# Last decode unit of the attention phase moved and given a different value buffer, direct staging of the mixed activations, and new PSUM tags for the output projection

A Trainium2 kernel in Tile, reviewed for correctness before it was run.

## The reference

~~~python
import math
import jax, jax.numpy as jnp
from jax import lax
import numpy as np
D_MODEL = 1024
BATCH = 1
SEQ = 1024
DEPTH = 1
DEC_BATCH = 1
DEC_SEQ = 64
PAST_LEN = 1024
CHUNK = 64
Q_BLOCK = 128
HEAD_DIM = 64
DIFF_HEADS = 4
SB_HEADS = 8
DIFF_WIDTH = DIFF_HEADS * 2 * HEAD_DIM
SB_WIDTH = SB_HEADS * HEAD_DIM
MIX_WIDTH = DIFF_WIDTH + SB_WIDTH
IN_WIDTH = 3 * MIX_WIDTH
D_FF = 4 * D_MODEL
EPS = 1e-6
NEG = -1e30
kernel_name = 'hymba_diff_stickbreaking_streaming_step'
def rmsnorm(x, g):
    xf = x.astype(jnp.float32)
    y = xf * lax.rsqrt(jnp.mean(xf * xf, axis=-1, keepdims=True) + EPS)
    return (y * g.astype(jnp.float32)).astype(x.dtype)
def alibi_slopes():
    return jnp.asarray(2.0 ** (-8.0 * np.arange(1, DIFF_HEADS + 1) / DIFF_HEADS), dtype=jnp.float32)
def lambda_init(layer):
    return 0.8 - 0.6 * math.exp(-0.3 * layer)
def modulate(c, w_ada, b_ada):
    m = jax.nn.silu(c) @ w_ada + b_ada
    return jnp.split(m[:, None, :], 6, axis=-1)
def split_proj(u):
    b, t, _ = u.shape
    cuts = [DIFF_WIDTH, 2 * DIFF_WIDTH, 3 * DIFF_WIDTH, 3 * DIFF_WIDTH + SB_WIDTH, 3 * DIFF_WIDTH + 2 * SB_WIDTH]
    qd, kd, vd, qs, ks, vs = jnp.split(u, cuts, axis=-1)
    qd = qd.reshape(b, t, DIFF_HEADS, 2, HEAD_DIM)
    kd = kd.reshape(b, t, DIFF_HEADS, 2 * HEAD_DIM)
    vd = vd.reshape(b, t, DIFF_HEADS, 2 * HEAD_DIM)
    qs = qs.reshape(b, t, SB_HEADS, HEAD_DIM)
    ks = ks.reshape(b, t, SB_HEADS, HEAD_DIM)
    vs = vs.reshape(b, t, SB_HEADS, HEAD_DIM)
    return qd, kd, vd, qs, ks, vs
def mix_queries(qd, qs, q_pos, kd, vd, ks, vs, k_pos, lam, subln_g, lam_init):
    f32 = jnp.float32
    b, tk = kd.shape[0], kd.shape[1]
    tq = qd.shape[1]
    scale = HEAD_DIM ** -0.5
    kd2 = kd.reshape(b, tk, DIFF_HEADS, 2, HEAD_DIM)
    s = jnp.einsum('bqhmd,bkhmd->bhmqk', qd.astype(f32), kd2.astype(f32)) * scale
    dist = jnp.abs(q_pos[:, None] - k_pos[None, :]).astype(f32)
    s = s - alibi_slopes()[None, :, None, None, None] * dist
    visible = (k_pos[None, :] // CHUNK) <= (q_pos[:, None] // CHUNK)
    p = jax.nn.softmax(jnp.where(visible, s, NEG), axis=-1)
    a = p[:, :, 0] - lam * p[:, :, 1]
    od = jnp.einsum('bhqk,bkhe->bqhe', a, vd.astype(f32))
    od = rmsnorm(od, subln_g) * (1.0 - lam_init)
    z = jnp.einsum('bqhd,bkhd->bhqk', qs.astype(f32), ks.astype(f32)) * scale
    earlier = k_pos[None, :] < q_pos[:, None]
    log_keep = jnp.where(earlier, jax.nn.log_sigmoid(-z), 0.0)
    between = lax.cumsum(log_keep, axis=3, reverse=True) - log_keep
    w = jnp.where(earlier, jnp.exp(jax.nn.log_sigmoid(z) + between), 0.0)
    osb = jnp.einsum('bhqk,bkhd->bqhd', w, vs.astype(f32))
    return jnp.concatenate([od.reshape(b, tq, DIFF_WIDTH), osb.reshape(b, tq, SB_WIDTH)], axis=-1)
def prompt_mix(qd, kd, vd, qs, ks, vs, lam, subln_g, lam_init):
    b, s = qd.shape[0], qd.shape[1]
    nblk = s // Q_BLOCK
    k_pos = jnp.arange(s)
    qd_blocks = qd.reshape(b, nblk, Q_BLOCK, DIFF_HEADS, 2, HEAD_DIM).swapaxes(0, 1)
    qs_blocks = qs.reshape(b, nblk, Q_BLOCK, SB_HEADS, HEAD_DIM).swapaxes(0, 1)
    def blk(args):
        i, qd_b, qs_b = args
        q_pos = i * Q_BLOCK + jnp.arange(Q_BLOCK)
        return mix_queries(qd_b, qs_b, q_pos, kd, vd, ks, vs, k_pos, lam, subln_g, lam_init)
    out = lax.map(blk, (jnp.arange(nblk), qd_blocks, qs_blocks))
    return out.swapaxes(0, 1).reshape(b, s, MIX_WIDTH)
def sample_mix(qd, kd, vd, qs, ks, vs, ck_d, cv_d, ck_s, cv_s, lam, subln_g, lam_init):
    past, t = ck_d.shape[1], qd.shape[1]
    q_pos = past + jnp.arange(t)
    k_pos = jnp.arange(past + t)
    kd_all = jnp.concatenate([ck_d.astype(kd.dtype), kd], axis=1)
    vd_all = jnp.concatenate([cv_d.astype(vd.dtype), vd], axis=1)
    ks_all = jnp.concatenate([ck_s.astype(ks.dtype), ks], axis=1)
    vs_all = jnp.concatenate([cv_s.astype(vs.dtype), vs], axis=1)
    return mix_queries(qd, qs, q_pos, kd_all, vd_all, ks_all, vs_all, k_pos, lam, subln_g, lam_init)
def pre(x, g, shift, scale):
    return rmsnorm(x, g) * (1.0 + scale) + shift
def post_add(x, y, g, gate):
    return x + gate * rmsnorm(y, g)
def ffn(h, w_up, w_down):
    return jnp.square(jax.nn.relu(h @ w_up)) @ w_down
def setup_inputs(seed: int = 0) -> dict:
    key = jax.random.key(seed)
    ks = jax.random.split(key, 24)
    f32 = jnp.float32
    nrm = lambda k, shape, s: jax.random.normal(k, shape, f32) * s
    gain = lambda k, shape: 1.0 + 0.1 * jax.random.normal(k, shape, f32)
    return {
        'x_prompt': nrm(ks[0], (BATCH, SEQ, D_MODEL), 1.0),
        'x_sample': nrm(ks[1], (DEC_BATCH, DEC_SEQ, D_MODEL), 1.0),
        'c_prompt': nrm(ks[2], (BATCH, D_MODEL), 1.0),
        'c_sample': nrm(ks[3], (DEC_BATCH, D_MODEL), 1.0),
        'cache_diff_k': nrm(ks[4], (DEPTH, DEC_BATCH, PAST_LEN, DIFF_HEADS, 2 * HEAD_DIM), 1.0),
        'cache_diff_v': nrm(ks[5], (DEPTH, DEC_BATCH, PAST_LEN, DIFF_HEADS, 2 * HEAD_DIM), 1.0),
        'cache_sb_k': nrm(ks[6], (DEPTH, DEC_BATCH, PAST_LEN, SB_HEADS, HEAD_DIM), 1.0),
        'cache_sb_v': nrm(ks[7], (DEPTH, DEC_BATCH, PAST_LEN, SB_HEADS, HEAD_DIM), 1.0),
        'w_ada': nrm(ks[8], (DEPTH, D_MODEL, 6 * D_MODEL), 0.2 * D_MODEL ** -0.5),
        'b_ada': nrm(ks[9], (DEPTH, 6 * D_MODEL), 0.02),
        'g_pre_mix': gain(ks[10], (DEPTH, D_MODEL)),
        'g_post_mix': gain(ks[11], (DEPTH, D_MODEL)),
        'w_in': nrm(ks[12], (DEPTH, D_MODEL, IN_WIDTH), D_MODEL ** -0.5),
        'lambda_q1': nrm(ks[13], (DEPTH, HEAD_DIM), 0.1),
        'lambda_k1': nrm(ks[14], (DEPTH, HEAD_DIM), 0.1),
        'lambda_q2': nrm(ks[15], (DEPTH, HEAD_DIM), 0.1),
        'lambda_k2': nrm(ks[16], (DEPTH, HEAD_DIM), 0.1),
        'diff_subln_g': gain(ks[17], (DEPTH, 2 * HEAD_DIM)),
        'w_out': nrm(ks[18], (DEPTH, MIX_WIDTH, D_MODEL), MIX_WIDTH ** -0.5),
        'g_pre_ffn': gain(ks[19], (DEPTH, D_MODEL)),
        'g_post_ffn': gain(ks[20], (DEPTH, D_MODEL)),
        'w_up': nrm(ks[21], (DEPTH, D_MODEL, D_FF), D_MODEL ** -0.5),
        'w_down': nrm(ks[22], (DEPTH, D_FF, D_MODEL), D_FF ** -0.5),
    }
def reference(x_prompt, x_sample, c_prompt, c_sample, cache_diff_k, cache_diff_v, cache_sb_k, cache_sb_v,
              w_ada, b_ada, g_pre_mix, g_post_mix, w_in, lambda_q1, lambda_k1, lambda_q2, lambda_k2,
              diff_subln_g, w_out, g_pre_ffn, g_post_ffn, w_up, w_down):
    hp, hs = x_prompt, x_sample
    dkp, dvp, skp, svp, dks, dvs, sks, svs = [], [], [], [], [], [], [], []
    for l in range(DEPTH):
        lam_init = lambda_init(l)
        f32 = jnp.float32
        lam = (jnp.exp(jnp.sum(lambda_q1[l].astype(f32) * lambda_k1[l].astype(f32)))
               - jnp.exp(jnp.sum(lambda_q2[l].astype(f32) * lambda_k2[l].astype(f32))) + lam_init)
        sh1p, sc1p, ga1p, sh2p, sc2p, ga2p = modulate(c_prompt, w_ada[l], b_ada[l])
        sh1s, sc1s, ga1s, sh2s, sc2s, ga2s = modulate(c_sample, w_ada[l], b_ada[l])
        qd, kd, vd, qs, ks_, vs = split_proj(pre(hp, g_pre_mix[l], sh1p, sc1p) @ w_in[l])
        mix_p = prompt_mix(qd, kd, vd, qs, ks_, vs, lam, diff_subln_g[l], lam_init).astype(hp.dtype)
        hp = post_add(hp, mix_p @ w_out[l], g_post_mix[l], ga1p)
        hp = post_add(hp, ffn(pre(hp, g_pre_ffn[l], sh2p, sc2p), w_up[l], w_down[l]), g_post_ffn[l], ga2p)
        dkp.append(kd); dvp.append(vd); skp.append(ks_); svp.append(vs)
        qd, kd, vd, qs, ks_, vs = split_proj(pre(hs, g_pre_mix[l], sh1s, sc1s) @ w_in[l])
        mix_s = sample_mix(qd, kd, vd, qs, ks_, vs, cache_diff_k[l], cache_diff_v[l], cache_sb_k[l], cache_sb_v[l],
                           lam, diff_subln_g[l], lam_init).astype(hs.dtype)
        hs = post_add(hs, mix_s @ w_out[l], g_post_mix[l], ga1s)
        hs = post_add(hs, ffn(pre(hs, g_pre_ffn[l], sh2s, sc2s), w_up[l], w_down[l]), g_post_ffn[l], ga2s)
        dks.append(kd); dvs.append(vd); sks.append(ks_); svs.append(vs)
    diff_k_prompt = jnp.stack(dkp)
    diff_v_prompt = jnp.stack(dvp)
    sb_k_prompt = jnp.stack(skp)
    sb_v_prompt = jnp.stack(svp)
    diff_k_sample = jnp.stack(dks)
    diff_v_sample = jnp.stack(dvs)
    sb_k_sample = jnp.stack(sks)
    sb_v_sample = jnp.stack(svs)
    return (hp, hs, diff_k_prompt, diff_v_prompt, sb_k_prompt, sb_v_prompt,
            diff_k_sample, diff_v_sample, sb_k_sample, sb_v_sample)
_drawn_inputs = setup_inputs
def setup_inputs(seed=0):
    import zlib
    import numpy as np
    out = dict(_drawn_inputs(seed))
    spreads = {}
    factors = {'cache_sb_k': 8.0,
     'cache_sb_v': 5.734,
     'g_post_mix': 4.371,
     'lambda_q1': 8.0,
     'lambda_k1': 8.0,
     'lambda_q2': 8.0,
     'lambda_k2': 8.0,
     'diff_subln_g': 5.767,
     'g_pre_ffn': 3.845,
     'g_post_ffn': 4.733}
    for name, (base, spread) in spreads.items():
        noise = np.random.default_rng([zlib.crc32(name.encode()), seed]).standard_normal(out[name].shape)
        drawn = base * np.exp(spread * noise) if base else spread * noise
        out[name] = __import__('jax').numpy.asarray(drawn.astype(out[name].dtype))
    for name, factor in factors.items():
        out[name] = (out[name] * factor).astype(out[name].dtype)
    return out
~~~

## The kernel before

This version passed the check below.

Parts that the change does not touch are left out, as marked.

~~~python
from contextlib import ExitStack
from itertools import chain
import numpy as np
import concourse.bass as bass
import concourse.tile as tile
from concourse import mybir
from concourse.masks import make_identity
F32 = mybir.dt.float32
F32R = mybir.dt.float32r
BF16 = mybir.dt.bfloat16
AF = mybir.ActivationFunctionType
ALU = mybir.AluOpType
P = 128
D = 1024
KT = D // P
TP = 1024
TS = 64
PAST = 1024
DFF = 4096
EPS = 1e-6
LAM_INIT = 0.2
BIG = 1e30
GRP = ((0, 384), (384, 384), (768, 320))
NTT = 9
def fr(ap):
    return ap.bitcast(F32)
def build(tc, I, O):
    nc = tc.nc
    ctx = ExitStack()
    sb = ctx.enter_context(tc.tile_pool(name="sb", bufs=1))
    pp = ctx.enter_context(tc.tile_pool(name="pp", bufs=2, space=bass.MemoryType.PSUM))
    dr = ctx.enter_context(tc.tile_pool(name="dr", bufs=1, space=bass.MemoryType.DRAM))
    at = tc.tile_pool(name="at", bufs=1)
    atp = at.__enter__()
    BUFS = dict(h=5, hs=1, w=6, raw=3, qk=10, v=2, s=11)
    def big(name, tag, shape, dt=F32R):
        return sb.tile(shape, dt, tag=tag, name=name, bufs=BUFS[tag])
    def small(shape, name, tag, dt=F32, bufs=2):
        return sb.tile(shape, dt, tag=tag, name=name, bufs=bufs)
    def brief(shape, name, tag, dt=F32, bufs=2):
        return atp.tile(shape, dt, tag=tag, name=name, bufs=bufs)
    def bank(name, tag):
        return pp.tile([P, 512], F32, tag=tag, name=name)
    load = nc.sync.dma_start
    mm = nc.tensor.matmul
    def split(src, hi, lo, eh=None, el=None):
        (eh or nc.scalar.copy)(hi, src)
        (el or nc.vector).tensor_tensor(lo, src, fr(hi), ALU.subtract)
    def halves(name, n=2):
        return [big(f"{name}_{i}", "s", [P, 512], F32) for i in range(n)]
    ident = sb.tile([P, P], F32, name="ident")
    make_identity(nc, ident)
    mhalf = sb.tile([P, 1], F32, name="mhalf")
# ... lines 54 to 105 left out
    sel = sb.tile([P, 2], F32, name="sel")
# ... lines 107 to 130 left out
    sc = sb.tile([P, KT, 32], F32, name="sc")
    nc.gpsimd.memset(sc, 0.0)
    sg = sb.tile([P, KT, 2], F32, name="sg")
    nc.scalar.activation(sg, cv, AF.Sigmoid)
    nc.vector.tensor_tensor(sc[:, :, 0:2], sg, cv, ALU.mult)
    colT = sb.tile([P, 24], F32, name="colT")
    colE = brief([P, 24], "colE", "ms", bufs=1)
    gsub = sb.tile([P, 1], F32, name="gsub")
# ... lines 139 to 144 left out
    gD = dr.tile([2, 2, D], F32, name="gD")
# ... lines 146 to 164 left out
    def modulation(first, cols, name):
        A, B = (sb.tile([P, KT, 2], F32, name=x + name) for x in "AB")
        def gen():
            for q in range(4):
                ks = slice(2 * q, 2 * q + 2)
                for part in range(2):
# ... lines 171 to 173 left out
                    R = big("R" + nm, "s", [P, 512], F32)[:, :256]
# ... lines 175 to 183 left out
    def gate_rows(first, gpost, name, slot, tags):
        for q in range(4):
            cols = slice(256 * q, 256 * q + 256)
            ps = yield from ada_rows(first + 256 * q, f"{name}{q}")
            R, G = (sb.tile([P, 512], F32, tag=t, name=f"{x}{name}{q}", bufs=BUFS.get(t, 2)) for x, t in zip("RG", tags))
# ... lines 189 to 199 left out
    def gate(name, slot, tag):
        GG = big("G" + name, tag, [P, 2, 1024], F32)
# ... lines 202 to 248 left out
    PW = {}
    hT = group_tiles("h1")
    A1, B1 = (sb.tile([P, KT, 2], F32, name=n) for n in ("A1", "B1"))
    def columns(ps, q):
        R = big(f"Rm{q}", "s", [P, 512], F32)
# ... lines 254 to 281 left out
    PS = [bank(f"p0{i}", tag) for i, tag in enumerate(("tr", "qk", "pv"))]
# ... lines 283 to 288 left out
    for i in range(3):
        PW[0, i] = big(f"w{i}0h", "w", [P, KT, P]), big(f"w{i}0l", "w", [P, KT, P])
    def first_weights(half, up=False):
        ks = slice(4 * half, 4 * half + 4)
        for i in range(3):
            c = unit_cols(0)[i]
            if up:
                load(w0[i][:, ks], w_in[:, ks, c : c + P])
                continue
            split(w0[i][:, ks], *(t[:, ks] for t in PW[0, i]), el=nc.vector)
    for q in range(4):
        for part, half in ((0, 0), (0, 1), (1, 0), (1, 1)):
# ... lines 301 to 305 left out
    for q in range(4):
        if q < 2:
            first_weights(q)
        for k in (2 * q, 2 * q + 1):
            px[k] = block_T(0, k, ("tr", "qk", "pv")[k % 3])
        ps = bank(f"pam{q}", "pj")
        for part in range(2):
            drain(ada_rows(D * part + 256 * q, f"m{q}{part}", ps[:, 256 * part : 256 * part + 256], pend))
        def work(ps=ps, q=q):
            columns(ps, q)
            for k in (2 * q, 2 * q + 1):
                block_mod(px[k], 0, k, None, k % 2 == 1)
        pend.append(work)
        if q == 3:
            pend.pop()()
# ... lines 321 to 326 left out
    lam4 = small([P, 4, 64], "lam4", "ah")
    for i, n in enumerate(("lambda_q1", "lambda_k1", "lambda_q2", "lambda_k2")):
        load(lam4[:, i, :], I[n][0].partition_broadcast(P))
    nlam = sb.tile([P, 1], F32, name="nlam")
    lsum = sb.tile([P, 2], F32, name="lsum")
# ... lines 332 to 334 left out
    nc.scalar.activation(lsum, lsum, AF.Exp)
    nc.vector.tensor_tensor(nlam, lsum[:, 1:2], lsum[:, 0:1], ALU.subtract)
    nc.vector.tensor_scalar(nlam, nlam, -LAM_INIT, None, ALU.add)
    sgn = sb.tile([P, 1], F32, name="sgn")
    nc.vector.memset(sgn, 1.0)
    nc.vector.tensor_copy(sgn[64:128], nlam[64:128])
    mixD = dr.tile([KT, P, TP + TS], F32, name="mixD")
    xD = dr.tile([NTT, P, D], F32, name="xD")
    smD = dr.tile([8, P, 2, TS], F32, name="smD")
    smV = dr.tile([8, TS, P], F32, name="smV")
    bd = atp.tile([P, 2, P], F32R, name="bd")
    for i in range(2):
        nc.scalar.copy(bd[:, i, :], zero)
    QZ = [sb.tile([P, 2 * P], F32R, name=f"qz{m}") for m in range(2)]
# ... lines 349 to 351 left out
    def pad_queries(u, m, t):
        r = slice(64 * m, 64 * m + 64)
        nc.gpsimd.tensor_copy(QZ[m][r], fr(U[u]["Q"][m][r, P * t : P * t + 2 * P]))
    def family(u):
        return (0, u * P) if u < 4 else (1, (u - 4) * P)
# ... lines 357 to 360 left out
    def natural(f, u, g, out, name):
        fam, uc = family(u)
        c0, n = GRP[g]
        nt = 3 if g < 2 else 2
        pt = bank("pn" + name, "pv")
        for i in range(nt):
            nc.tensor.transpose(pt[:, i * P : (i + 1) * P], f[:, i * P : (i + 1) * P], ident)
# ... lines 368 to 377 left out
    U = [dict() for _ in range(8)]
    vlast = sb.tile([P, 1], F32, name="vlast")
    def proj_q(u, g, wq):
        c0, n = GRP[g]
        qs = -0.125 if u < 4 else 0.125
        if g == 0:
            U[u]["Q"] = [big(f"Q{u}{m}", "qk", [P, TP]) for m in range(2)]
        Q = U[u]["Q"]
        if u + g:
            ps = bank(f"pq{u}{g}", "pj")
            yield from dense_T(ps, wq, hT, g)
        else:
            ps = PS[0]
        w = min(n, TP - c0)
        for m in range(2):
            r, o = slice(64 * m, 64 * m + 64), slice(64 - 64 * m, 128 - 64 * m)
            nc.scalar.mul(Q[m][r, c0 : c0 + w], ps[r, :w], qs)
            nc.vector.scalar_tensor_tensor(Q[m][o, c0 : c0 + w], ps[r, :w], qs, fr(Q[m][r, c0 : c0 + w]), ALU.mult, ALU.subtract)
        if g == 2:
            qsm = brief([P, TS], f"qsm{u}", "ms", bufs=1)
            nc.scalar.mul(qsm, ps[:, 256:320], qs)
            load(smD[u, :, 0, :], qsm)
    def proj_k(u, g, wk):
        c0, n = GRP[g]
        if g == 0:
            U[u]["Kd"] = [big(f"K{u}{m}", "qk", [P, TP]) for m in range(2)]
            U[u]["Kl"] = big(f"Kl{u}", "qk", [P, TP])
        Kd, Kl = U[u]["Kd"], U[u]["Kl"]
        if u + g:
            ps = bank(f"pk{u}{g}", "pj")
            yield from dense_T(ps, wk, hT, g)
        else:
            ps = PS[1]
        w = min(n, TP - c0)
        cols = slice(c0, c0 + w)
        kf = small([P, 384], f"kf{u}{g}", "kf", bufs=2)
        nc.scalar.copy(kf[:, :n], ps[:, :n])
        for m in range(2):
            r, o = slice(64 * m, 64 * m + 64), slice(64 - 64 * m, 128 - 64 * m)
            nc.scalar.copy(Kd[m][r, cols], ps[r, :w])
            nc.scalar.copy(Kd[m][o, cols], ps[r, :w])
            nc.vector.tensor_tensor(Kl[r, cols], ps[r, :w], fr(Kd[m][r, cols]), ALU.subtract)
        if g == 2:
            load(smD[u, :, 1, :], kf[:, 256:320])
        natural(kf, u, g, kout, f"k{u}{g}")
        yield 0.33
    def proj_v(u, g, wv):
        c0, n = GRP[g]
        if g == 0:
            U[u]["V"] = big(f"V{u}", "v", [P, 8, 2, P])
        V = U[u]["V"]
        if u + g:
            ps = bank(f"pv{u}{g}", "pj")
            yield from dense_T(ps, wv, hT, g)
        else:
# ... lines 433 to 436 left out
        if u >= 4:
            df = small([P, 384], f"df{u}{g}", "kf", bufs=2)
            if g == 0:
                nc.gpsimd.tensor_copy(df[:, 0:1], vf[:, 0:1])
            else:
                nc.gpsimd.tensor_tensor(df[:, 0:1], vf[:, 0:1], vlast, ALU.subtract)
            nc.gpsimd.tensor_tensor(df[:, 1:w], vf[:, 1:w], vf[:, 0 : w - 1], ALU.subtract)
            if g < 2:
                nc.gpsimd.tensor_copy(vlast, vf[:, w - 1 : w])
        ptv, o = natural(vf, u, g, vout, f"v{u}{g}")
        if g == 2:
            load(smV[u], o[:TS, 2])
        ms = slice(3 * g, min(3 * g + 3, 8))
        if u >= 4:
            yield 0.33
            pt = bank(f"pdv{u}{g}", "pj")
            for i in range(ms.stop - ms.start):
                nc.tensor.transpose(pt[:, i * P : (i + 1) * P], df[:, i * P : (i + 1) * P], ident)
# ... lines 455 to 458 left out
        else:
            q4 = V.rearrange("p m a (b d) -> p m (a b) d", b=2)
            h_, l_ = q4[:, ms, 0::3, :], q4[:, ms, 1:3, :]
            src = src.rearrange("p t (a d) -> p t a d", a=2)
        split(src, h_, l_)
        yield 0.33
    def proj(u, g):
        for i, f in enumerate((proj_q, proj_k, proj_v)):
            if (u, i) not in PW:
                PW[u, i] = proj_weights(u, i)
            for n, c in enumerate(f(u, g, PW[u, i])):
                yield c
                if u == 0 and g == 1:
                    n += (0, 8, 17)[i]
                    if n >= 5 and (n - 5) % 2 == 0 and (n - 5) // 2 < KT:
                        k = (n - 5) // 2
                        block_mod(block_T(2, k, "tr"), 2, k, nc.gpsimd, k % 2 == 1)
                        yield 0.4
            if g == 2 and u < 7:
                PW[u + 1, i] = proj_weights(u + 1, i)
    def ready_1():
        for m in range(3, 6):
            norm_inplace(xn[m], m)
        for k in range(KT):
            block_mod(block_T(1, k, "tr"), 1, k, nc.gpsimd, k % 2 == 1)
    def qk(u, m, t, c0, w, name):
        S = U[u]
        ps = bank(name, "qk")
        qt = slice(P * t, P * t + P)
        mm(ps[:, :w], lhsT=S["Q"][m][:, qt], rhs=S["Kd"][m][:, c0 : c0 + w], start=True, stop=False)
        mm(ps[:, :w], lhsT=QZ[m][:, (t % 2) * P : (t % 2 + 1) * P], rhs=S["Kl"][:, c0 : c0 + w], start=False, stop=True)
# ... lines 490 to 492 left out
    def transposed(srcs, name, kr=P):
        pt = bank("pt" + name, "tr")
        for i, a in enumerate(srcs):
            nc.tensor.transpose(pt[:kr, i * P : (i + 1) * P], a, ident)
        n = len(srcs) * P
        ah, al = (small([P, 512], f"{x}{name}", x, F32R, bufs=2) for x in ("ah", "al"))
        split(pt[:kr, :n], ah[:kr, :n], al[:kr, :n])
        return ah, al
    def apply_rows(po, parts, values):
# ... lines 502 to 511 left out
        for blocks, kr, name, pre in parts:
            if pre:
                pre()
            pend.append((*transposed(blocks, name, kr), blocks, kr))
            yield 0.11 * len(blocks)
            if len(pend) == 2:
# ... lines 518 to 524 left out
    def exp_rows(e, mn, l):
        for i, a in enumerate(e):
            nc.scalar.activation(a, a, AF.Exp, bias=mn, scale=-1.0, accum_out=l[:, i : i + 1])
        for i in range(1, len(e)):
            nc.vector.tensor_tensor(l[:, 0:1], l[:, 0:1], l[:, i : i + 1], ALU.add)
    def to_mix(od, rows, mx, name):
        pt = bank(f"pm{name}", "pv")
        nc.tensor.transpose(pt[:, :rows], od[:rows], ident[:rows, :rows])
        nc.scalar.activation(mx, pt[:, :rows], AF.Copy, scale=gsub)
    mixes = {}
    class Diff:
# ... lines 536 to 542 left out
        def score(self):
            u, t = self.u, self.t
            if t == 0:
                tables[u] = big(f"T{u}", "raw", [P, 1024], F32)
                load(tables[u], I["dist"][u])
            T = tables[u]
            ch = chunks(P * (t + 1))
            self.e, self.l = [], []
            for m in range(2):
                s = halves(f"s{self.name}{m}", len(ch))
                e = [a[:, :w] for a, (_, w) in zip(s, ch)]
                mn = brief([P, 2], f"mn{self.name}{m}", "mn", bufs=4)
                for c, (c0, w) in enumerate(ch):
                    ps = qk(u, m, t, c0, w, f"pz{self.name}{m}{c}")
                    o = 896 - P * t + c0
                    nc.vector.tensor_tensor_reduce(
# ... lines 559 to 562 left out
                exp_rows(e, mn[:, len(ch) - 1 : len(ch)], l)
                self.e.append(e)
                self.l.append(l[:, 0:1])
            cf = brief([P, 1], f"cf{self.name}", "cf", bufs=3)
            nc.vector.reciprocal(cf, self.l[1])
            nc.vector.scalar_tensor_tensor(cf, self.l[0], nlam, cf, ALU.mult, ALU.mult)
            self.cf = cf
        def apply(self):
            u, t = self.u, self.t
            V = U[u]["V"]
            self.po = po = bank(f"po{self.name}", "pv")
            parts = []
            for c, (c0, w) in enumerate(chunks(P * (t + 1))):
                e0, e1 = self.e[0][c], self.e[1][c]
                def pre(e0=e0, e1=e1):
                    nc.vector.scalar_tensor_tensor(e0, e1, self.cf, e0, ALU.mult, ALU.add)
                parts.append(([e0[:, i : i + P] for i in range(0, w, P)], P, f"{self.name}{c}", pre))
            yield from apply_rows(po, parts, lambda j: V[:, j])
            le = brief([P, 1], f"le{self.name}", "le", bufs=1)
            nc.gpsimd.tensor_scalar(le, self.l[0], self.l[0], EPS, ALU.mult, ALU.mult)
            od = brief([P, P], f"od{self.name}", "od", bufs=1)
            o1 = brief([P, P], f"o1{self.name}", "o1", bufs=1)
            nc.scalar.copy(o1, po[:, P:256])
            nc.vector.tensor_tensor(od, po[:, 0:P], o1, ALU.add)
            r = rstd(sumsq([od], P, f"ssd{self.name}", [o1]), P, f"rsd{self.name}", add=le, inv=1.0 / P)
            nc.gpsimd.tensor_scalar(od, od, r, None, ALU.mult)
            self.od = od
        def finish(self):
# ... lines 591 to 595 left out
            if t % 2 == 1:
                load(mixD[u, :, (t - 1) * P : (t + 1) * P], mx)
    def stick(s, kp):
        n = len(s)
        for c in reversed(range(n)):
# ... lines 601 to 604 left out
            if c < n - 1:
                nc.gpsimd.tensor_tensor(s[c][:, w - 1 : w], s[c][:, w - 1 : w], kp[c + 1][:, 0:1], ALU.mult)
    def taken(s, kp):
        n = len(s)
# ... lines 609 to 611 left out
    def earlier(s, kp, n):
        for a, f in ((s, 0.0), (kp, 1.0)):
            nc.gpsimd.affine_select(a, a, pattern=[[-1, n]], compare_op=ALU.is_gt, fill=f, base=0, channel_multiplier=1)
    class Stick:
        def __init__(self, u, q, hd):
# ... lines 617 to 620 left out
        def score(self):
            u, q, hd = self.u, self.q, self.hd
            self.w = []
            for t in (2 * q, 2 * q + 1):
                ch = chunks(P * (t + 1))
                s, kp = ([a[:, :w] for a, (_, w) in zip(halves(f"{x}{self.name}{t}", len(ch)), ch)] for x in "sk")
                for c, (c0, w) in enumerate(ch):
                    ps = qk(u, hd, t, c0, w, f"pz{self.name}{t}{c}")
                    nc.scalar.activation(s[c], ps, AF.Sigmoid)
                    nc.scalar.activation(kp[c], ps, AF.Sigmoid, scale=-1.0)
                    yield 0.43 * w / 512
                d = s[-1][:, -P:]
                nc.gpsimd.affine_select(d, d, pattern=[[-1, P]], compare_op=ALU.is_gt, fill=0.0, base=0, channel_multiplier=1)
                taken(s, kp)
                self.w.append(s)
        def apply(self):
            u, q, hd = self.u, self.q, self.hd
            r, o = slice(64 * hd, 64 * hd + 64), slice(64 - 64 * hd, 128 - 64 * hd)
            V = U[u]["V"]
            po = bank(f"po{self.name}", "pv")
            pend = []
            def times(jp, ah, al):
                for i in range(2):
# ... lines 644 to 646 left out
                    out = po[:, P:256] if lone else po[:, 0:256]
                    cc = slice(256, 384) if lone else slice(256 * i, 256 * i + 256)
                    mm(out, lhsT=v, rhs=ah[:, cc], start=(j == 0), stop=False, skip_group_check=True)
                    mm(out, lhsT=v, rhs=al[:, cc], start=False, stop=lone, skip_group_check=True)
            for jp in range(q + 1):
                blocks = [(j, t) for j in (2 * jp, 2 * jp + 1) for t in range(2) if not (j == 2 * q + 1 and t == 0)]
                src = [self.w[t][j // 4][:, (j % 4) * P : (j % 4 + 1) * P] for j, t in blocks]
                pend.append((jp, *transposed(src, f"{self.name}{jp}")))
                yield 0.11 * len(src)
                if len(pend) == 2:
# ... lines 657 to 662 left out
            if hd == 0:
                mixes[u] = brief([P, 256], f"mx{self.name}", "mx", bufs=1)
            mx = mixes[u]
            ot = brief([P, 256], f"ot{self.name}", "so2", bufs=1)
            nc.scalar.copy(ot[r], po[o, 0:256])
            nc.vector.tensor_tensor(mx[r], po[r, 0:256], ot[r], ALU.add)
            if hd == 1:
                load(mixD[u, :, 256 * q : 256 * q + 256], mx)
        def finish(self):
            pass
    ck = [I[n].rearrange("l b (t p) h d -> p (l b t) (h d)", p=P) for n in ("cache_diff_k", "cache_sb_k")]
    cvv = [I[n].rearrange("l b (t p) h d -> p (l b t) (h d)", p=P) for n in ("cache_diff_v", "cache_sb_v")]
    SCH = ((0, 512), (512, 512), (1024, 64))
    class Sample:
        def __init__(self, u):
            self.u, self.name, self.cost = u, f"S{u}", 6.3
        def ready(self):
            pass
        def cache(self):
            u = self.u
            fam, uc = family(u)
            kr = big(f"ckr{u}", "raw", [P, 8, P], F32)
            load(kr, ck[fam][:, :, uc : uc + P])
            vr = big(f"cvr{u}", "raw", [P, 8, P], F32)
            load(vr, cvv[fam][:, :, uc : uc + P])
            kn = small([P, 2, TS], f"kn{u}", "kf")
            load(kn, smD[u])
            vn = small([TS, P], f"vn{u}", "kf")
            load(vn, smV[u])
            kh, kl = (big(f"ck{x}{u}", "qk", [P, PAST]) for x in "hl")
            for half in range(2):
                ps = bank(f"pck{u}{half}", "qk")
                for i in range(4):
                    nc.tensor.transpose(ps[:, i * P : (i + 1) * P], kr[:, 4 * half + i, :], ident)
                cols = slice(512 * half, 512 * half + 512)
                split(ps, kh[:, cols], kl[:, cols])
                yield 0.43
            Kn = brief([P, 2, TS], f"Kn{u}", "Kn", F32R, bufs=1)
            split(kn[:, 1, :], Kn[:, 0, :], Kn[:, 1, :])
            for m in range(2):
                r = slice(64 * m, 64 * m + 64)
                split(kn[r, 0, :], bd[r, 0, r], bd[r, 1, r])
            self.keys = [(kh[:, 0:512], kl[:, 0:512]), (kh[:, 512:], kl[:, 512:]), (Kn[:, 0, :], Kn[:, 1, :])]
            Vn = brief([TS, 2, P], f"Vn{u}", "Vn", F32R, bufs=1)
            split(vn, Vn[:, 0, :], Vn[:, 1, :])
            V = []
            for i in range(2):
                v = big(f"cv{u}{i}", "qk", [P, 4, 2, P])
                split(vr[:, 4 * i : 4 * i + 4], v[:, :, 0, :], v[:, :, 1, :], el=nc.gpsimd)
                V.append(v)
            self.V = lambda j: V[j // 4][:, j % 4] if j < 8 else Vn
        def products(self, c):
            w = SCH[c][1]
            ps = bank(f"pz{self.name}{c}", "qk")
            h_, l_ = self.keys[c]
            mm(ps[:, :w], lhsT=bd[:, 0, :], rhs=h_, start=True, stop=False)
            mm(ps[:, :w], lhsT=bd[:, 0, :], rhs=l_, start=False, stop=False)
            mm(ps[:, :w], lhsT=bd[:, 1, :], rhs=h_, start=False, stop=True)
            return ps[:, :w]
        def row(self, n):
            return halves(f"{n}{self.u}") + [brief([P, TS], f"{n}t{self.u}", "stl", bufs=2)]
        def score(self):
            u = self.u
            yield from self.cache()
            if u < 4:
                T = self.row("Ts")
                for a, (c0, w) in zip(T, SCH):
                    load(a, I["dist_s"][u, :, c0 : c0 + w])
                s = self.row("ss")
                mn = brief([P, 3], f"smn{u}", "smn")
                for c in range(3):
                    nc.vector.tensor_tensor_reduce(
                        s[c], self.products(c), T[c], op0=ALU.add, op1=ALU.min,
                        scale=1.0, scalar=(3e38 if c == 0 else mn[:, c - 1 : c]), accum_out=mn[:, c : c + 1])
                    yield 0.65
                l = brief([P, 3], f"sl{u}", "sl", bufs=2)
                exp_rows(s, mn[:, 2:3], l)
                nc.vector.reciprocal(l[:, 0:1], l[:, 0:1])
                nc.vector.tensor_tensor(l[:, 0:1], l[:, 0:1], sgn, ALU.mult)
                self.l = l[:, 0:1]
            else:
                s, kp = self.row("ss"), self.row("sk")
                for c in range(3):
                    ps = self.products(c)
                    nc.scalar.activation(s[c], ps, AF.Sigmoid)
                    nc.scalar.activation(kp[c], ps, AF.Sigmoid, scale=-1.0)
                    yield 0.65
                for hd in range(2):
                    r = slice(64 * hd, 64 * hd + 64)
                    earlier(s[2][r], kp[2][r], TS)
                stick(s, kp)
            self.s = s
        def apply(self):
            u, s = self.u, self.s
            po = bank(f"po{self.name}", "pv")
            parts = [([s[c][:, i * P : (i + 1) * P] for i in range(4)], P, f"{self.name}{c}", None) for c in range(2)]
            yield from apply_rows(po, parts + [([s[2]], TS, f"{self.name}2", None)], self.V)
            o2 = brief([P, 256], f"so2{u}", "so2", bufs=1)
            od = brief([P, P], f"sod{u}", "od", bufs=1)
            if u < 4:
# ... lines 763 to 767 left out
                r = rstd(sumsq([od[:TS]], TS, f"sss{u}", [o3]), TS, f"srs{u}", inv=1.0 / P)
                nc.gpsimd.tensor_scalar(od[:TS], od[:TS], r[:TS], None, ALU.mult)
            else:
                nc.scalar.copy(o2, po[:, 0:256])
                for hd in range(2):
                    r = slice(64 * hd, 64 * hd + 64)
                    nc.vector.tensor_tensor(od[r, 0:64], o2[r, 64 * hd : 64 * hd + 64], o2[r, 128 + 64 * hd : 192 + 64 * hd], ALU.add)
            self.od = od
        def finish(self):
# ... lines 777 to 780 left out
            else:
                pt = bank(f"pm{self.name}", "tr")
                nc.tensor.transpose(pt[:64, :P], self.od[:, 0:64], ident)
                nc.scalar.copy(ms[0:64], pt[0:64, 0:64])
                nc.scalar.copy(ms[64:128], pt[0:64, 64:128])
            load(mixD[u, :, TP:], ms)
    class Filler:
        def __init__(self):
            self.todo, self.debt = [], 0.0
        def add(self, gen, cost, name=None):
            self.todo.append([gen, cost, name])
        def left(self):
            return sum(x[1] for x in self.todo)
        def spend(self, c):
            self.debt += c
            while self.debt > 0 and self.todo:
                x = next(self.todo[0][0], None)
                if x is None:
                    self.todo.pop(0)
                else:
                    self.todo[0][1] -= x
                    self.debt -= x
            if not self.todo:
                self.debt = 0.0
        def cost_to(self, name):
            c = 0.0
            for x in self.todo:
                c += x[1]
                if x[2] == name:
                    return c
            return 0.0
        def until(self, name):
            while any(x[2] == name for x in self.todo):
                drain(self.todo.pop(0)[0])
                self.debt = 0.0
    def merge(a, b):
        a, b = iter(a), iter(b)
        while True:
            x, y = next(a, None), next(b, None)
            if x is None and y is None:
                return
            yield (x or 0.0) + (y or 0.0)
    A2, B2, mod2 = modulation(3 * D, colT, "m2")
    fill = Filler()
    sections = []
    for u in range(4):
        sections.append([Diff(u, t) for t in range(8)])
    for u in range(4, 8):
        sections.append([Stick(u, q, hd) for q in range(4) for hd in range(2)])
    for u in range(7):
        if u != 3:
            sections[u + 1].insert((1,1,2,2,1,1,2)[u], Sample(u))
    sections[3].append(Sample(3))
    sections[7].insert(8, Sample(7))
    steps = [st for sec in sections for st in sec]
    need = []
    for u in range(8):
        sec = [st for st in sections[u] if not isinstance(st, Sample)]
        for st, g in zip((sec[0], sec[2], sec[6]), range(3)):
            need.append((steps.index(st), (u, g)))
    cost = [st.cost for st in steps]
    drain(proj(0, 0))
    ready_1()
    for m in range(6, 9):
        norm_inplace(xn[m], m)
    rows = chain(gate_rows(2 * D, I["g_post_mix"], "r1", 0, ("s", "s")), mod2)
    rows2 = gate_rows(5 * D, I["g_post_ffn"], "r2", 1, ("s", "s"))
    def some(rows, n):
        for c in rows:
            if c is None:
                n -= 1
                if n == 0:
                    return
            else:
                yield c
    for u in range(8):
        for g in range(3):
            if u + g:
                fill.add(proj(u, g), 12, (u, g))
            if u > 1 and g < 2:
                fill.add(some(rows, 1), 1)
    steps[0].ready()
    drain(steps[0].score())
    prev = None
    for j, st in enumerate(steps):
        nxt = steps[j + 1] if j + 1 < len(steps) else None
        for i, mark in need:
            if i == j + 1:
                fill.until(mark)
        ratio = max([fill.cost_to(mark) / sum(cost[j : i - 1]) for i, mark in need if i > j + 1 and sum(cost[j : i - 1]) > 0] + [0.0])
        if nxt is not None:
            nxt.ready()
        for c in merge(st.apply(), nxt.score() if nxt is not None else ()):
            fill.spend(c * ratio)
        if prev is not None:
            prev.finish()
        prev = st
    for x in fill.todo:
        drain(x[0])
    prev.finish()
    wo = []
    w_out = I["w_out"][0].rearrange("(k p) n -> p k n", p=P)
    for k in range(KT):
        wo.append(weights(w_out[:, k, :], [P, 1024], f"wo{k}", ("w", "w") if k < 3 else ("qk", "qk"), el=nc.gpsimd))
    mT = group_tiles("m")
    for g, (c0, n) in enumerate(GRP):
        hi, lo = mT[g]
        for k in range(KT):
            st = big(f"mst{g}{k}", "s", [P, 512], F32)
            load(st[:, :n], mixD[k, :, c0 : c0 + n])
            split(st[:, :n], hi[:, k, :n], lo[:, k, :n])
            if g == 2:
                nc.vector.tensor_tensor(hi[:, k, 320:384], st[:, 256:320], fr(hi[:, k, 256:320]), ALU.subtract)
    GG1 = gate("g1", 0, "v")
    h2 = [None] * 3
    pend = []
    def tail_T(m, xn):
        g = m // 3
        if h2[g] is None:
            h2[g] = pair("h2", g)
        modulated_T(xn, m, A2, B2, h2, f"b{m}")
    for m in range(NTT):
        g, off = m // 3, (m % 3) * P
        hi, lo = mT[g]
        src, rows = x_rows(m)
        x = halves(f"xr{m}")
        load_halves(x, src, rows)
        pss = []
        for i in range(2):
            ps = bank(f"py{m}{i}", "qk" if i else "pv")
            cols = slice(512 * i, 512 * i + 512)
            for k in range(KT):
                wh, wl = wo[k]
                mm(ps, lhsT=hi[:, k, off : off + P], rhs=wh[:, cols], start=(k == 0), stop=False)
                mm(ps, lhsT=hi[:, k, off : off + P], rhs=wl[:, cols], start=False, stop=(m == 8 and k == 7))
                if m < 8:
                    mm(ps, lhsT=lo[:, k, off : off + P], rhs=wh[:, cols], start=False, stop=(k == 7))
            pss.append(ps)
        if pend:
            tail_T(*pend.pop())
        if m == 8:
            ysm = halves("ysm")
            for i in range(2):
                nc.scalar.copy(ysm[i][:TS], pss[i][64:128, :])
                nc.vector.tensor_tensor(ysm[i][:TS], ysm[i][:TS], pss[i][:TS, :], ALU.add)
            pss = ysm
        xn = halves(f"xn{m}")
        jk = [small([P, 512], f"jk{m}{i}", "ah") for i in range(2)]
        for i in range(2):
            nc.vector.tensor_tensor(xn[i][:rows], pss[i][:rows], GG1[:rows, int(m == 8), 512 * i : 512 * i + 512], ALU.mult)
        r = rstd(sumsq([p[:rows] for p in pss], rows, f"sso{m}", jk), rows, f"rso{m}")
        for i in range(2):
            nc.vector.scalar_tensor_tensor(x[i][:rows], xn[i][:rows], r[:rows], x[i][:rows], ALU.mult, ALU.add)
            load(xD[m, :rows, 512 * i : 512 * i + 512], x[i][:rows])
        r = rstd(sumsq([a[:rows] for a in x], rows, f"ssb{m}", jk), rows, f"rsb{m}")
        for i in range(2):
            nc.scalar.activation(xn[i][:rows], x[i][:rows], AF.Copy, scale=r[:rows])
        pend.append((m, xn))
    w_up = I["w_up"][0].rearrange("(k p) n -> p k n", p=P)
    w_dn = I["w_down"][0].rearrange("(j p) n -> p j n", p=P)
    at.__exit__(None, None, None)
    ffp = ctx.enter_context(tc.tile_pool(name="ff", bufs=1))
    acc = [big(f"acc{m}", "qk", [P, 1024], F32) for m in range(NTT)]
    NB = DFF // 256
    def up_tiles(b):
        hid = []
        for g in range(3):
            if g == 2:
                a = big(f"r{b}{g}", "v", [P, 2, 2, 384])
                rh, rl = [a[:, 0, 0], a[:, 0, 1]], [a[:, 1, 0], a[:, 1, 1]]
            else:
                rh = [big(f"rh{b}{g}{i}", "s", [P, 384]) for i in range(2)]
                if g == 0:
                    rl = [big(f"rl{b}{g}{i}", "s", [P, 384]) for i in range(2)]
                else:
                    rl = [small([P, 384], f"rl{b}{g}{i}", ("ah", "al")[i], F32R) for i in range(2)]
            hid.append((rh, rl))
        return hid
    def split_weights(src, shape, name, pool, tag, bufs, el):
        raw = big(name + "r", "raw", shape, F32)
        hi, lo = (pool.tile(shape, F32R, tag=tag, name=name + x, bufs=bufs) for x in "hl")
        load(raw, src)
        split(raw, hi, lo, el=el)
        return hi, lo
    def up_weights(b, i):
        pool, tag, bufs = (sb, "w", BUFS["w"]) if i else (ffp, "w2", 2)
        return split_weights(w_up[:, :, (2 * b + i) * P : (2 * b + i + 1) * P], [P, KT, P], f"wu{b}{i}", pool, tag, bufs, nc.vector)
    def down_weights(b, i, spare=False):
        pool, tag, bufs = (ffp, "w2", 2) if spare else (sb, "w", BUFS["w"])
        return split_weights(w_dn[:, 2 * b + i, :], [P, 1024], f"wd{b}{i}", pool, tag, bufs, nc.vector if i else nc.gpsimd)
    def up(b, i, g, wu, hid):
        n = GRP[g][1]
        rh, rl = hid[g]
        ps = bank(f"pu{b}{g}{i}", "pj")
        drain(dense_T(ps, wu, h2, g))
        sq = small([P, 384], f"sq{b}{g}{i}", "kf")
        nc.scalar.activation(sq[:, :n], ps[:, :n], AF.Relu)
        nc.vector.tensor_tensor(sq[:, :n], sq[:, :n], sq[:, :n], ALU.mult)
        split(sq[:, :n], rh[i][:, :n], rl[i][:, :n])
        if g == 2:
            nc.vector.tensor_tensor(rh[i][:, 320:384], sq[:, 256:320], fr(rh[i][:, 256:320]), ALU.subtract)
    def down(b, m, blocks, then=None):
        g, off = m // 3, (m % 3) * P
        terms = [(hid[g][0][j], hid[g][1][j], wd[j]) for hid, wd in blocks for j in range(2)]
        for i in range(2):
            cols = slice(512 * i, 512 * i + 512)
            ps = bank(f"pd{b}{m}{i}", ("pv", "tr", "qk")[(2 * m + i) % 3])
            for j, (rh, rl, (wh, wl)) in enumerate(terms):
                end = j == len(terms) - 1
                mm(ps, lhsT=rh[:, off : off + P], rhs=wh[:, cols], start=(j == 0), stop=False)
# ... lines 991 to 1001 left out
    def last_down(b, m, blocks, G):
        rows = P if m < 8 else TS
        ss = small([P, 2], f"ssf{m}", "ss", bufs=4)
        xy = big(f"xy{m}", "h", [P, 2, 1024], F32)
        x, y = xy[:, 0], xy[:, 1]
        load(x[:rows], xD[m, :rows, :])
        def half(i, ps):
# ... lines 1009 to 1012 left out
            nc.scalar.activation(ps[:rows], a[:rows], AF.Square, accum_out=ss[:rows, i : i + 1])
            cols = slice(512 * i, 512 * i + 512)
            nc.vector.tensor_tensor(y[:rows, cols], a[:rows], G[:rows, cols], ALU.mult)
        down(b, m, blocks, half)
        def finish():
            nc.gpsimd.tensor_tensor(ss[:rows, 0:1], ss[:rows, 0:1], ss[:rows, 1:2], ALU.add)
            r = rstd(ss[:rows, 0:1], rows, f"rsf{m}")
            out = y_p[m * P : (m + 1) * P, :] if m < 8 else y_s
            for i in range(2):
                cols = slice(512 * i, 512 * i + 512)
                nc.vector.scalar_tensor_tensor(y[:rows, cols], y[:rows, cols], r[:rows], x[:rows, cols], ALU.mult, ALU.add)
                load(out[:, cols], y[:rows, cols])
# ... lines 1025 to 1032 left out
    for b in range(NB - 1):
# ... lines 1034 to 1045 left out
        if last:
# ... lines 1047 to 1049 left out
            for m in (8, *range(8)):
                done.append(last_down(b, m, [(hid, wd), (nh, wd2)], GG2[:, int(m == 8)]))
                if len(done) == 2:
                    done.pop(0)()
# ... lines 1054 to 1056 left out
_INS = [
# ... lines 1058 to 1061 left out
_OUTS = [
# ... lines 1063 to 1081 left out
def kernel(**inputs):
# ... lines 1083 to 1088 left out
    for name, a in given.items():
        arrays[f"in_{name}"] = a
        I[name] = nc.dram_tensor(f"in_{name}", a.shape, mybir.dt.from_np(a.dtype), kind="ExternalInput").ap()
    for name, shape in _OUTS:
        O[name] = nc.dram_tensor(f"out_{name}", shape, F32, kind="ExternalOutput").ap()
# ... lines 1094 to 1098 left out
~~~

## The change

The change shortens the hand-over from attention to the output projection. `Sample(7)` runs one step earlier, and its cached values go into the idle `v` slot, so two `qk` slots free up sooner for the `w_out` halves. The mixed activations are loaded straight into the `lo` tiles and split there in a few wide instructions, with no `s` staging tiles. The output-projection banks are spread over `pj`, `pv` and `qk`, so consecutive row tiles do not queue on the same pair of banks.

~~~diff
--- before.py
+++ after.py
@@ -704,13 +704,15 @@
                 split(kn[r, 0, :], bd[r, 0, r], bd[r, 1, r])
             self.keys = [(kh[:, 0:512], kl[:, 0:512]), (kh[:, 512:], kl[:, 512:]), (Kn[:, 0, :], Kn[:, 1, :])]
             Vn = brief([TS, 2, P], f"Vn{u}", "Vn", F32R, bufs=1)
             split(vn, Vn[:, 0, :], Vn[:, 1, :])
-            V = []
-            for i in range(2):
-                v = big(f"cv{u}{i}", "qk", [P, 4, 2, P])
+            if u < 7:
+                V = [big(f"cv{u}{i}", "qk", [P, 4, 2, P]) for i in range(2)]
+            else:
+                V = big(f"cv{u}", "v", [P, 8, 2, P])
+                V = [V[:, 4 * i : 4 * i + 4] for i in range(2)]
+            for i, v in enumerate(V):
                 split(vr[:, 4 * i : 4 * i + 4], v[:, :, 0, :], v[:, :, 1, :], el=nc.gpsimd)
-                V.append(v)
             self.V = lambda j: V[j // 4][:, j % 4] if j < 8 else Vn
         def products(self, c):
             w = SCH[c][1]
             ps = bank(f"pz{self.name}{c}", "qk")
@@ -830,9 +832,9 @@
     for u in range(7):
         if u != 3:
             sections[u + 1].insert((1,1,2,2,1,1,2)[u], Sample(u))
     sections[3].append(Sample(3))
-    sections[7].insert(8, Sample(7))
+    sections[7].insert(7, Sample(7))
     steps = [st for sec in sections for st in sec]
     need = []
     for u in range(8):
         sec = [st for st in sections[u] if not isinstance(st, Sample)]
@@ -885,13 +887,13 @@
     mT = group_tiles("m")
     for g, (c0, n) in enumerate(GRP):
         hi, lo = mT[g]
         for k in range(KT):
-            st = big(f"mst{g}{k}", "s", [P, 512], F32)
-            load(st[:, :n], mixD[k, :, c0 : c0 + n])
-            split(st[:, :n], hi[:, k, :n], lo[:, k, :n])
+            load(fr(lo[:, k, :n]), mixD[k, :, c0 : c0 + n])
+        for k in (slice(0, 4), slice(4, 7), slice(7, 8)):
+            split(fr(lo[:, k, :n]), hi[:, k, :n], lo[:, k, :n])
             if g == 2:
-                nc.vector.tensor_tensor(hi[:, k, 320:384], st[:, 256:320], fr(hi[:, k, 256:320]), ALU.subtract)
+                nc.gpsimd.tensor_copy(hi[:, k, 320:384], fr(lo[:, k, 256:320]))
     GG1 = gate("g1", 0, "v")
     h2 = [None] * 3
     pend = []
     def tail_T(m, xn):
@@ -906,9 +908,9 @@
         x = halves(f"xr{m}")
         load_halves(x, src, rows)
         pss = []
         for i in range(2):
-            ps = bank(f"py{m}{i}", "qk" if i else "pv")
+            ps = bank(f"py{m}{i}", ("pv", "qk")[i] if m % 2 else "pj")
             cols = slice(512 * i, 512 * i + 512)
             for k in range(KT):
                 wh, wl = wo[k]
                 mm(ps, lhsT=hi[:, k, off : off + P], rhs=wh[:, cols], start=(k == 0), stop=False)
~~~

## The check

The check is the build for the chip, then a run in the instruction-level simulator with its race detector on. The run must end, and the outputs must be finite and agree with the reference within bounds. The ways it can end:

A. it passes
B. a data race: two accesses to the same memory (SBUF, PSUM or DRAM) that nothing orders, a PSUM bank conflict among them
C. a semaphore race: a wait that different increments can meet, or an increment or clear that is not ordered with a wait and can change what the wait sees
D. deadlock or hang: instructions wait on each other for ever, whether the build finds the cycle, the simulator stops, or the run times out
E. NaN or inf turns up in an output or on the way
F. wrong values: finite, but they differ from the reference by more than the check allows
G. a read of memory that was never written or still holds another tile's data, or an access out of bounds
H. the build refuses the kernel: no space, an operand or instruction that the hardware rules do not allow, or a check of the builder such as low-precision accumulation
I. the chip stops the program with an error

## The review, before the run

**Order of `Sample(7)` against `proj(7, 2)` (highest risk).** After `Sample(6)` is inserted at 2, section 7 is S00, S01, Sa6, S10, S11, S20, S21, S30, S31. `insert(8, ...)` put Sa7 between S30 and S31. `insert(7, ...)` puts it before S30.

`need` is built without Samples, so `(7, 2)` is still forced only when S30 is next. Sa7's `cache()` is emitted in the step before that, merged with S21's `apply`. Before its first yield it issues `load(kn, smD[u])` and `load(vn, smV[u])`. Those regions are written only by the g == 2 parts of `proj_q`, `proj_k` and `proj_v`. Tile orders accesses in the order the code emits them. A load emitted first would therefore read never-written DRAM, which is NaN, and the later write would only become a WAR.

Only the filler's pacing protects this:
- `ratio` aims to finish `(7, 2)` by the end of the S21 step, not by its start.
- Estimated Stick costs are 1.1, 2.4, 3.7 and 5.0 for q = 0..3; Sample is 6.3.
- The deadline for `(7, 1)` sets a ratio near 2 at S01. That step also carries Sa6's score (2.81), so spending runs about 4 units into `(7, 2)` early.
- Following Sa6, S10, S11 and S20, about 10.2 of the listed 12 units are spent when S21 starts.
- The q and k stores are emitted by then.
- The `smV` store needs all 24 `dense_T` yields plus 0.33. That is about 9.9 if the yield scales with n = 320, and 11.9 if it is a flat 0.48.

`dense_T` is not shown, so this stays open. It is the place that deserves the least trust. A miss shows as NaN.

**`v` slots (2).** V7 and V6 hold them. `cv7` needs V6, whose last reader is the last Stick of section 6, emitted earlier. `GG1` follows once V7 or `cv7` is released. No cycle. The shape `[P, 8, 2, P]` matches. The comprehension reads the old `V` before rebinding, and `self.V` indexes the slices correctly.

**`qk` slots (10).** U7 holds 5 and Sa6 held 4. `kh` and `kl` need one Sa6 release, and Sa6 is complete by then. Safe.

**`s`, `so2`, `od`, `mx`.** S21 holds 4 `s` tiles and Sa7 adds at most 4, under 11. Sa7 no longer sits between hd 0 and hd 1 of a Stick pair, so `mx` is unaffected. `od` lives until `finish()`, and Sticks do not take that tag.

**`kf` (2).** `kn` and `vn` may hold both slots while the filler asks for one. Their readers do not depend on the filler's later tiles, so they can be scheduled first.

**`mT` staging.** The DMA writes `fr(lo[:, k, :n])`, `hi` is copied from it, and `lo` is overwritten in place at identical addresses. Tile sees RAW and WAR on the same tile. The k slices cover 0..7 once. For g == 2, `hi[320:384]` now copies the finished `lo[256:320]`, the same value as before. GpSimd writing an F32R tile has a precedent in `pad_queries`. A residual doubt is a builder rule about F32 DMA writes into an F32R matmul operand; the final writer does output F32R.

**PSUM.** Even m takes two `pj` banks; odd m takes one `pv` and one `qk`. Each tag has 2 banks, and each `py` fills one bank of 512 fp32, the limit the Trainium skill's "PSUM — Partial Sum Buffer" page gives. `tail_T` of m = 0 waits for `mT[0]`, which m = 2's matmuls release. That deadlocks only if the hidden `modulated_T` holds both `pj` banks; block transposes elsewhere use mostly `tr`. Start and stop flags are unchanged.

**Numerics.** The arithmetic terms are the same as before.

The pacing estimate leaves the `smV` order undecided. Passing is the single most likely outcome, by a narrow margin over an uninitialised read showing as NaN.

A 0.41, B 0.01, C 0.01, D 0.05, E 0.25, F 0.03, G 0.18, H 0.05, I 0.01

Forecast: A

## The result

The version produced NaN or inf.

~~~text
NonfiniteError: smV_489 has 8192 nan elements, 100%
~~~

## The repair

A later version passed the same check. Against the failing version:

~~~diff
--- before.py
+++ after.py
@@ -827,19 +827,19 @@
     sections = []
     for u in range(4):
         sections.append([Diff(u, t) for t in range(8)])
     for u in range(4, 8):
         sections.append([Stick(u, q, hd) for q in range(4) for hd in range(2)])
     for u in range(7):
         if u != 3:
             sections[u + 1].insert((1,1,2,2,1,1,2)[u], Sample(u))
     sections[3].append(Sample(3))
-    sections[7].insert(7, Sample(7))
+    sections[7].insert(8, Sample(7))
     steps = [st for sec in sections for st in sec]
     need = []
     for u in range(8):
         sec = [st for st in sections[u] if not isinstance(st, Sample)]
         for st, g in zip((sec[0], sec[2], sec[6]), range(3)):
             need.append((steps.index(st), (u, g)))
     cost = [st.cost for st in steps]
     drain(proj(0, 0))
     ready_1()
~~~

## Why

**The fault.** The line is `sections[7].insert(7, Sample(7))`. After `Sample(6)` goes in at index 2, section 7 is S00, S01, Sa6, S10, S11, S20, S21, S30, S31. Here Sqh stands for `Stick(7, q, hd)`, and Sa6 and Sa7 for the samples. Index 8 put Sa7 after S30; index 7 puts it between S21 and S30.

`Sample.cache()` reads `smD[7]` and `smV[7]`, which only the `g == 2` parts of `proj(7, 2)` write. Before the drain that follows the step loop, the only point that guarantees this projection is emitted is `fill.until(mark)`. Its position comes from `need`, which filters the samples out: `if not isinstance(st, Sample)`. So `(7, 2)` is tied to `sec[6]`, which is S30, and is drained when S30 is the next step.

- **Before the change:** in the S21 step S30 is next, so `(7, 2)` is drained. Sa7's `score()` starts in the S30 step, afterwards.
- **After the change:** in the S21 step Sa7 is next. `merge(st.apply(), nxt.score() ...)` starts its `score()`, and `load(vn, smV[u])` is emitted before `cache()` first yields. `until` for `(7, 2)` fires only in the Sa7 step, one step late.

The pacing also moved. `sum(cost[j : i - 1])` ended with S20 before. With Sa7 in front of S30 it also includes S21, so the rule plans part of `(7, 2)` for the S21 step itself. Any spending there follows the first yields of `merge`, hence follows the load. The store `load(smV[u], o[:TS, 2])` comes late in the last of the three generators of `proj`, so it is among the last things emitted.

Dependencies follow the order in which the code emits accesses. A load emitted first has no writer to wait for, and the later store merely waits for the load. The load therefore read memory filled with NaN.

**The message.** `smV` is `[8, TS, P]`, and one unit's slice is 64 × 128 = 8192 elements. "8192 nan elements, 100%" is exactly one such slice, wholly unwritten. A store of NaN would have the same size, but the projection code is unchanged and passed before and after. The message does not print the unit. Only `Sample(7)` was moved; each other sample stands after the step that forces its own projection.

**The repair.** Its single changed line restores `sections[7].insert(8, Sample(7))`. Sa7 is then scored in the S30 step, after `until` has drained `(7, 2)`, so the store is emitted first and the load depends on it. This cures the order and does not merely silence the check.

The `v` slot for `cv7`, the in-place split into `lo`, the GpSimd copy into `hi[:, k, 320:384]` and the `pj` banks all stay in the repaired version, which passed. They have nothing to do with the fault.

Adding `Sample(7)` to `need` as a second user of `(7, 2)` should also cure it (not run).

**Not settled.** The exact amount of `(7, 2)` emitted when Sa7 began is not shown, since the Stick costs and `dense_T` are left out. `load(kn, smD[u])` precedes the `smV` load and is not named, which fits the q and k stores having been emitted in time, but the message does not prove it.

## On a chip

Yes, by the code: the load is ordered before the store, so `vn` would take whatever bytes that DRAM held, and the 64 new value rows of unit 7 would enter the sample output as those bytes instead of as this run's projection, finite or not; nothing shown would report an error. NaN itself comes from the simulator's fill. No chip run is shown.

## The review in hindsight

The review named the cause but chose another letter. It found that `need` ignores samples, that the loads are emitted before the first yield, and that "Only the filler's pacing protects this". It named that place as the least trusted and gave E 0.25 and G 0.18, together 0.43, against 0.41 for A.

The step that went wrong is the attempt to settle the order by estimate: "about 10.2 of the listed 12 units are spent when S21 starts". It rested on "Estimated Stick costs" and ended with the order "undecided". An order that nothing enforces was then left at about even odds, and with its failure divided between E and G, A became the largest single letter.

The visible code gave a stronger argument. `sum(cost[j : i - 1])` now includes S21, so the pacing rule plans a share of `(7, 2)` for after the load, and the `smV` store sits near the very end of that projection. The review had both halves, "by the end of the S21 step, not by its start" and the store at about 9.9 to 11.9 of the 12 units, but did not let them decide. Its clearances of the `v` slots, the `mT` staging and the PSUM tags agree with the repaired version, which kept them all and passed.

## What to carry to other kernels

When a consumer is moved earlier in a step list, find the exact statement that forces its producer to be emitted first, and check that the deadline table counts that consumer at all. Pacing or a cost estimate is no ordering. Where dependencies are tracked in emission order, a read emitted before its write gets no wait on that write, and here it read a slice that was 100% NaN. Also check whether the insertion shifts the index that the deadline or the pacing is computed from.
